# A change to a kernel

A Trainium2 kernel in raw Bass. Each change is traced through the code before it is run; then its result is given, and at the end why.

## The inputs

From the reference program:

~~~python
D_MODEL = 1024
BATCH = 1
SEQ = 256
DEPTH = 1
GRID_W = 64
CTX_LEN = 256
RMS_EPS = 1e-6
N_MOD = 6
NA_HEADS = 8
NA_HEAD_DIM = 64
NA_WIDTH = NA_HEADS * NA_HEAD_DIM
WIN_ROWS = 8
WIN_COLS = 16
NA_QCB = 16
NA_KCB = 32
HG_HEADS = 4
HG_DK = 128
HG_DV = 128
HG_KEY_WIDTH = HG_HEADS * HG_DK
HG_WIDTH = HG_HEADS * HG_DV
HG_CHUNK = 64
GQA_Q_HEADS = 8
GQA_KV_HEADS = 2
GQA_HEAD_DIM = 64
GQA_Q_WIDTH = GQA_Q_HEADS * GQA_HEAD_DIM
GQA_KV_WIDTH = GQA_KV_HEADS * GQA_HEAD_DIM
GQA_BLOCK = 128
ROPE_THETA = 10000.0
N_BRANCHES = 3
BRANCH_W = 512
N_GROUPS = 4
EXPERTS_PER_GROUP = 4
N_EXPERTS = N_GROUPS * EXPERTS_PER_GROUP
TOP_K = 2
EXPERT_HIDDEN = 512
IN_SPLITS = (NA_WIDTH, NA_WIDTH, NA_WIDTH,
             HG_KEY_WIDTH, HG_KEY_WIDTH, HG_KEY_WIDTH, HG_WIDTH, HG_WIDTH,
             GQA_Q_WIDTH, GQA_KV_WIDTH, GQA_KV_WIDTH,
             D_MODEL, D_MODEL, D_MODEL)
kernel_name = 'hybrid_na_hgrn2_gqa_hmoe_dit'
_drawn_inputs = setup_inputs
def setup_inputs(seed: int = 0) -> dict:
    key = jax.random.key(seed)
    ks = iter(jax.random.split(key, 32))
    d = D_MODEL
    def nrm(shape, s):
        return jax.random.normal(next(ks), shape, jnp.float32) * s
    return {
        'x': nrm((BATCH, SEQ, d), 1.0),
        'c': nrm((BATCH, d), 1.0),
        'ctx': nrm((BATCH, CTX_LEN, d), 1.0),
        'c_ctx': nrm((d,), 1.0),
        'w_ada': nrm((DEPTH, d, N_MOD * d), 0.5 * d ** -0.5),
        'b_ada': nrm((DEPTH, N_MOD * d), 0.02),
        'g_mix': 1.0 + nrm((DEPTH, d), 0.1),
        'g_ffn': 1.0 + nrm((DEPTH, d), 0.1),
        'w_in': nrm((DEPTH, d, IN_COLS), d ** -0.5),
        'na_rpb': nrm((DEPTH, NA_HEADS, 2 * WIN_ROWS - 1, 2 * WIN_COLS - 1), 0.1),
        'hg_lb_logits': nrm((DEPTH, 2, HG_KEY_WIDTH), 1.0),
        'hg_norm_g': 1.0 + nrm((DEPTH, HG_DV), 0.1),
        'gqa_qnorm_g': 1.0 + nrm((DEPTH, GQA_HEAD_DIM), 0.1),
        'gqa_knorm_g': 1.0 + nrm((DEPTH, GQA_HEAD_DIM), 0.1),
        'w_branch': nrm((DEPTH, N_BRANCHES, BRANCH_W, d), BRANCH_W ** -0.5),
        'w_out': nrm((DEPTH, d, d), d ** -0.5),
        'w_group_router': nrm((DEPTH, d, N_GROUPS), d ** -0.5),
        'b_group_router': nrm((DEPTH, N_GROUPS), 0.01),
        'w_expert_router': nrm((DEPTH, d, N_EXPERTS), d ** -0.5),
        'b_expert_router': nrm((DEPTH, N_EXPERTS), 0.01),
        'w_exp_gate': nrm((DEPTH, N_EXPERTS, d, EXPERT_HIDDEN), d ** -0.5),
        'w_exp_up': nrm((DEPTH, N_EXPERTS, d, EXPERT_HIDDEN), d ** -0.5),
        'w_exp_down': nrm((DEPTH, N_EXPERTS, EXPERT_HIDDEN, d), EXPERT_HIDDEN ** -0.5),
        'g_final': 1.0 + nrm((d,), 0.1),
    }
def setup_inputs(seed=0):
    import zlib
    import numpy as np
    out = dict(_drawn_inputs(seed))
    spreads = {}
    factors = {'b_ada': 3.642,
     'g_mix': 2.972,
     'na_rpb': 8.0,
     'hg_norm_g': 4.031,
     'gqa_qnorm_g': 8.0,
     'gqa_knorm_g': 8.0,
     'b_group_router': 53.874,
     'b_expert_router': 64.0,
     'g_ffn': 4.481}
    for name, (base, spread) in spreads.items():
        noise = np.random.default_rng([zlib.crc32(name.encode()), seed]).standard_normal(out[name].shape)
        drawn = base * np.exp(spread * noise) if base else spread * noise
        out[name] = jnp.asarray(drawn.astype(out[name].dtype))
    for name, factor in factors.items():
        out[name] = (out[name] * factor).astype(out[name].dtype)
    return out
~~~

## The kernel

This version passes the check below. Parts that the changes do not touch are left out, as marked.

~~~python
import numpy as np
import concourse.bass as bass
from concourse import mybir
from concourse.alu_op_type import AluOpType as ALU
from contextlib import ExitStack
F32 = mybir.dt.float32
I32 = mybir.dt.int32
I8 = mybir.dt.int8
ACT = mybir.ActivationFunctionType
AX = mybir.AxisListType
P = 128
D = 1024
KD = D // P
L = 256
# ... lines 15 to 40 left out
SLOT = 4096
RING = (3, 4, 5, 6, 7, 0, 9, 8, 1, 2, 10)
PASS_SLOTS = ((3, 4), (5, 6), (1, 2))
LAST = PAIRS - 1
STORED = LAST * P
HALVES = 6 * PAIRS
SLOT_OF = [n % FSLOTS for n in range(len(FRONT))]
USES = [len([n for n in range(1, len(FRONT)) if SLOT_OF[n] == s]) for s in range(FSLOTS)]
MIXES = 4
MIX_K = KD // MIXES
def taken(n):
    return n + 1
def earlier(n):
    return [m for m in range(n) if SLOT_OF[m] == SLOT_OF[n]]
def group_fills(name):
    if name in ("ff", "fb", "hi", "nk", "nv"):
        n = 4
    elif name[:2] in ("br",):
        n = 4
    else:
        n = 2
    return [(name, i, "dve" if name[:2] in ("br", "ou") else "act") for i in range(n)]
# ... lines 63 to 69 stand in the diff
LOOP_SUMS = 6
PARTS = 4
PART_K = KD // PARTS
PARTS_AFTER = ("hq", "hg", "hi", "nk", "nq", "nv", "gq", "gkv")
def fill_no(name, i=0):
    return [f[:2] for f in FILLS].index((name, i))
def emptied(n):
    who = FILLS[n][2]
    return who, sum(f[2] == who for f in FILLS[:n + 1])
UNITS = [(k, t, c) for k in ("na", "gq") for t in range(NT) for c in range(4)]
STEPS = len(UNITS)
FILLER = [n for n in range(fill_no("gq"), fill_no("br0"))]
FILLER_AT = {i: [] for i in range(STEPS)}
for _i, _n in enumerate(FILLER):
    FILLER_AT[_i * STEPS // len(FILLER)].append(_n)
G_STEP = [i for i in range(STEPS) if fill_no("gkv", 1) in FILLER_AT[i]][0]
GATE_FILLS = fill_no("gate5", 1)
LEVELS = 8
SHARED = [("mix", g) for g in range(MIXES)] + [("kc", i) for i in range(4)]
# ... lines 89 to 99 left out
def build(nc, d):
    ctx = ExitStack()
    with ctx:
        TOTAL = 56327
        sb = ctx.enter_context(nc.sbuf_tensor("sb", [P, TOTAL], F32))
        banks = [ctx.enter_context(nc.psum_tensor(f"bank{i}", [P, 512], F32)) for i in range(8)]
# ... lines 106 to 108 left out
        pv_bank = banks[7]
        route_bank = (banks[7], banks[6])
        def at(start, *dims):
            n = int(np.prod(dims))
            v = sb[:, start:start + n]
            if len(dims) == 2:
                v = v.rearrange("p (a b) -> p a b", b=dims[1])
            if len(dims) == 3:
                v = v.rearrange("p (a b c) -> p a b c", b=dims[1], c=dims[2])
            return v
        slot = [at(i * SLOT, SLOT) for i in range(9)]
        A0 = FSLOTS * SLOT
# ... lines 121 to 124 left out
        Y = at(A0 + 7168, 8, L)
        X = at(A0 + 9216, 8, L)
        HALF = HGH * L
        probs = at(A0 + 7168, 2, 512)
        probsT = at(A0 + 8192, 2, 512)
        ada_mix = [at(o, KD, 512) for o in (A0, A0 + SLOT, A0 + 2 * SLOT)]
        gkv = at(A0 + 11264, 4, 256)
        B0 = A0 + 3 * SLOT
        hT = at(B0, KD, 2 * L)
        F0 = B0 + 4096
        T_lat = at(F0, 8, L)
        forget = at(F0, 2, 8, L)
        ada_mix.append(at(F0, KD, 512))
        sq = at(F0 + SLOT, KD, 512)
        F_ctx = at(F0 + 2048, 8, L)
        Kc = at(F0 + 4096, 8, L)
        kcn = at(F0 + 6144, 8, L)
        gates = at(F0 + 2048, 3 * KD, L)
        o_sb, o_tmp = at(F0, 4, L), at(F0 + 1024, 4, L)
# ... lines 144 to 149 stand in the diff
        x_nat = at(C0 + 2048, NT, D)
        ada_rows = at(C0 + 2048, 2, 512)
        AT = at(C0 + 4096, 4, 512)
        k_both = at(C0 + 6144, HGH, L)
        k_level = at(A0 + 11264, HGH, L)
        yT = at(C0 + 4096, KD, L)
        g_sq = at(C0 + 4096, 1536)
        g_rot = at(C0 + 5632, NT, 512)
        k_rot = at(C0 + 6656, NT, 128)
        h_sb = at(C0, KD, P)
        g_last = at(C0 + 4096, D)
        he = at(C0 + 5120, EH)
        sl = at(C0 + 5632, EH)
        heT = at(C0 + 6656, KH, P)
        y_sb = at(C0 + 7168, D)
        S0 = at(C0 + 7168, 8, P)
        row2 = at(C0 + 7168, D)
        bT = at(C0 + 8192, 4, L)
        na_q = at(C0 + 9216, 4, L)
        aT = na_q
        slot.append(at(C0 + 8192, SLOT))
# ... lines 171 to 175 left out
        normed, xg, sq_out = at(0, NT, D), at(2048, NT, 512), (at(3072, 1024), slot[9][:, 2048:3072])
        y_back = at(7 * SLOT, 2 * NT, D)
        acc = at(C0 + 8192, NT, D)
# ... lines 179 to 187 left out
        def sm(name):
            o, dims = SM[name]
            return small[:, o:o + int(np.prod(dims))] if len(dims) == 1 else at(E0 + o, *dims)
        ident, ones, slots_iota = sm("ident"), sm("ones"), sm("iota")
        qcos, qsin = keep(128, NT, HD), keep(128, NT, HD)
        kcos, ksin = keep(128, NT, HD), keep(128, NT, HD)
        keep(SLOT // 2 - 6 * NT * HD)
        tail_half = at(E0 + SM["cos"][0], SLOT // 2)
# ... lines 196 to 200 left out
        warm = keep(1)
# ... lines 202 to 206 left out
        ones_now = at(C0 + 768, P)
# ... lines 208 to 222 left out
        spare = keep(NT * D, NT, D)
# ... lines 224 to 226 left out
        ada_sum = {g: at(F0 + 4096 + 512 * i, 512) for i, g in enumerate(ROW_GROUPS)}
# ... lines 228 to 233 left out
        token_rows = ctx.enter_context(nc.sbuf_tensor("token_rows", [P, LAST], I32))
        token_of = keep(NT * NE, NT, NE)
        masks = ctx.enter_context(nc.sbuf_tensor("masks", [P, LEVELS - 1, P], I8))
        passes = ctx.enter_context(nc.sbuf_tensor("passes", [1, 1], I32))
        def sem(name):
            return ctx.enter_context(nc.semaphore(name))
        x_in = [sem(f"x_in{i}") for i in range(4)]
        mix_in, ff_in = [sem(f"mix_in{i}") for i in range(MIXES)], [sem(f"ff_in{i}") for i in range(4)]
        first_in = sem("first_small_in")
        mix_ready, mix_out = sem("mix_ready"), sem("mix_out")
        sq_by = {"act": sem("sq_by_act"), "dve": sem("sq_by_dve")}
        c_in, small_in, bias_in, masks_in, xnat_in, glast_in = [sem(n) for n in (
            "c_in", "small_in", "bias_in", "masks_in", "xnat_in", "glast_in")]
        w_in_ = [sem(f"weights_in{i}") for i in range(SLOTS)]
        w_used = sem("weights_used")
        ada_in, ada_part_used, ada_summed = [sem("ada_in0"), sem("ada_in1")], sem("ada_part_used"), sem("ada_summed")
        fill_ready = sem("fill_ready")
        out_by = {"act": sem("fill_out_act"), "dve": sem("fill_out_dve")}
        shared_ready, shared_out = sem("shared_ready"), sem("shared_out")
# ... lines 253 to 258 stand in the diff
        xy_ready, k_level_ready = sem("xy_ready"), sem("k_level_ready")
        o_sq, o_rec, b_ready = sem("o_sq"), sem("o_rec"), sem("b_ready")
        g_sum, g_root, g_rec, gqa_ready = sem("g_sum"), sem("g_root"), sem("g_rec"), sem("gqa_ready")
        g_tab = sem("g_tab")
        scores_ready, max_ready, exp_ready = sem("scores_ready"), sem("max_ready"), sem("exp_ready")
        norm_ready, pv_ready, pv_out = sem("norm_ready"), sem("pv_ready"), sem("pv_out")
        sig_gates = sem("sig_gates")
        brow_in, row5_in = sem("brow_in"), sem("row5_in")
        row5_ready, row5_out = sem("row5_ready"), sem("row5_out")
        x1_ready, x1_sum, x1_root, xn_ready = sem("x1_ready"), sem("x1_sum"), sem("x1_root"), sem("xn_ready")
        x1_bias_ready, x1_rec = sem("x1_bias_ready"), sem("x1_rec")
        xT_ready = sem("xT_ready")
        xT_out = {"act": sem("xT_out_act"), "dve": sem("xT_out_dve")}
        shift_ready, shift_sum, const_ready = sem("shift_ready"), sem("shift_sum"), sem("const_ready")
        router_ready, gexp_in, gexp_out = sem("router_ready"), sem("gexp_in"), sem("gexp_out")
        member_ready, pos_ready, passes_ready = sem("member_ready"), sem("pos_ready"), sem("passes_ready")
        choice_ready = sem("choice_ready")
        token_of_ready, token_sum, token_rows_ready = sem("token_of_ready"), sem("token_sum"), sem("token_rows_ready")
        rows_cleared = sem("rows_cleared")
# ... lines 278 to 308 left out
        @block.sync
        def _(sp):
            def load(s, row):
                sp.dma_start(slot[s], d["expert_w"][bass.ds(row, 1), :, :].rearrange("a p n -> p (a n)")
                             if not isinstance(row, int) else d["expert_w"][row, :, :]).then_inc(w_in_[s], 16)
            def load_half(q, e, blocks=range(4)):
                n, kind, h = q // 6, q // 2 % 3, q % 2
                s = RING[q % len(RING)]
                a, b = 512 * blocks[0], 512 * (blocks[-1] + 1)
                sp.dma_start(half[s][e][:, a:b], d["expert_w"][6 * n + 3 * e + kind, :, 2048 * h + a:2048 * h + b])\
                  .then_inc(w_in_[s], 16)
            def wait_half_used(q):
                n, kind, h = q // 6, q // 2 % 3, q % 2
                if kind == 2:
                    sp.wait_ge(down_ready, 2 * n + h + 1)
                elif h == 0:
                    sp.wait_ge(half_used, 2 * n + kind + 1)
                else:
                    sp.wait_ge((gate_ready, up_ready)[kind], n + 1)
# ... lines 328 to 337 stand in the diff
                    sp.dma_start(small[:, SMALL_FIRST:SMALL], d["small_w"][:, SMALL_FIRST:SMALL]).then_inc(small_in, 16)
            sp.dma_start(masks[:, :, :], d["level_masks"]).then_inc(masks_in, 16)
            for n, name in enumerate(FRONT):
                if name == "ff":
                    continue
                if earlier(n):
                    sp.wait_ge(w_used, taken(earlier(n)[-1]))
                if name == "gate5":
                    sp.wait_ge(pv_out, 2)
                    load_both(0)
                    load_half(1, 0)
                    sp.wait_ge(shared_out, shared_no("ada", POOLED[LOOP_SUMS - 1]) + 1)
                    load_half(4, 0)
                    sp.wait_ge(gqa_ready, 1)
                    load_half(10, 1)
                cols = SLOT // 2 if name == "gkv" else SLOT
                s = SLOT_OF[n]
                sp.dma_start(slot[s][:, 0:cols], d["front_w"][n, :, 0:cols]).then_inc(w_in_[s], 16)
                if name == "hq":
                    sp.wait_ge(ones_set, 1)
                    for q in range(2 * NT):
                        sp.dma_start(d["y_rows"][q * P:q * P + P, :].rearrange("p (a b) -> p a b", b=256),
                                     zeros.unsqueeze(1).broadcast_to([P, 4, 256])).then_inc(rows_cleared, 16)
# ... lines 361 to 419 left out
        def _(pool):
            steps = [0]
            def link(ins):
                steps[0] += 1
                ins.then_inc(p_step, 1)
                pool.wait_ge(p_step, steps[0])
            pool.wait_ge(small_in, 16)
            for c_, s_, g in ((qcos, qsin, "gqn"), (kcos, ksin, "gkn")):
                gn = sm(g).unsqueeze(1).broadcast_to([P, NT, HD])
                gs = sm(g + "_swapped").unsqueeze(1).broadcast_to([P, NT, HD])
                pool.tensor_tensor(c_, sm("cos"), gn, ALU.mult)
                last = pool.tensor_tensor(s_, sm("sin"), gs, ALU.mult)
            last.then_inc(g_tab, 1)
            pool.wait_ge(c_ready, 1)
            for q in range(PARTS * len(POOLED)):
# ... lines 435 to 441 left out
                link(pool.tensor_tensor(w, w, cvec[:, k0:k0 + PART_K, 0:1].broadcast_to([P, PART_K, 512]), ALU.mult))
# ... lines 443 to 453 left out
            rq = g_ms[:, 0:16].unsqueeze(2).broadcast_to([P, 16, HD])
            rk = g_ms[:, 16:24].rearrange("p (a b) -> p a b", b=2).unsqueeze(3).broadcast_to([P, 4, 2, HD])
# ... lines 456 to 459 left out
            for x, rot, c_, s_, nh in ((gq, g_rot, qcos, qsin, NH), (gkv, k_rot, kcos, ksin, 2)):
                for t in range(NT):
# ... lines 462 to 464 left out
                    for f in range(2):
                        ins = pool.tensor_tensor(rv[:, :, :, f, :], xv[:, :, :, 1 - f, :],
                                                 sv[:, :, f, :].unsqueeze(1).broadcast_to([P, nh, 2, 16]), ALU.mult)
                    link(ins)
                    xh = x[:, t, 0:nh * HD].rearrange("p (h c) -> p h c", c=HD)
                    link(pool.tensor_tensor(xh, xh, c_[:, t, :].unsqueeze(1).broadcast_to([P, nh, HD]), ALU.mult))
                    link(pool.tensor_tensor(x[:, t, 0:nh * HD], x[:, t, 0:nh * HD], rot[:, t, :], ALU.add))
            kx = gkv[:, NT:4, 0:128].rearrange("p t (h c) -> p t h c", c=HD)
            gk = sm("gkn").unsqueeze(1).unsqueeze(1).broadcast_to([P, 2, 2, HD])
            pool.tensor_tensor(kx, kx, gk, ALU.mult).then_inc(gqa_ready, 1)
            pool.wait_ge(rows_cleared, 16 * 2 * NT)
            for n in range(LAST):
                pool.wait_ge(token_rows_ready, 2 * n + 2)
                pool.wait_ge(y_out, 2 * n + 2)
                pool.indirect_dma_start(d["y_rows"][:, :], bass.IndirectOffsetOnAxis(token_rows[:, n:n + 1], 0), y_sb, None,
                                        bounds_check=2 * L - 1, oob_is_err=False).then_inc(y_stored, 16)
            pool.wait_ge(up_ready, LAST)
            pool.wait_ge(y_stored, 16 * LAST)
            for q in range(2 * NT):
                pool.dma_start(y_back[:, q, :], d["y_rows"][q * P:q * P + P, :]).then_inc(y_in[q], 16)
            pool.nop()
        @block.scalar
# ... lines 487 to 507 stand in the diff
                name, i, who = FILLS[n]
                assert who == "act"
                ps = banks[BANK_OF[n]]
                act.wait_ge(fill_ready, n + 1)
                two = ps[:, :].rearrange("p (a b) -> p a b", a=2)
                done = out_by["act"]
                if name in ("ff", "fb"):
                    act.activation(forget[:, :, 4 * (name == "fb") + i, :], two, ACT.Sigmoid).then_inc(done, 1)
                elif name in ("hq", "hg"):
                    raw, sig = (QR, sig_q) if name == "hq" else (bT, sig_g)
                    act.activation(raw[:, 2 * i:2 * i + 2, :], two, ACT.Copy)
                    act.activation(sig[:, 2 * i:2 * i + 2, :], two, ACT.Sigmoid).then_inc(done, 1)
                elif name == "hi":
                    act.activation(v_hg[:, i, :], ps[:, :], ACT.Copy).then_inc(done, 1)
                elif name == "nk":
                    act.activation(na_k[:, i, :], ps[:, :], ACT.Copy).then_inc(done, 1)
                elif name == "nq":
                    act.activation(na_q[:, 2 * i:2 * i + 2, :], two, ACT.Copy, scale=QSCALE).then_inc(done, 1)
                elif name == "nv":
                    if i == 0:
                        act.wait_ge(silu_hg, 2)
                    act.activation(na_v[:, i, :], ps[:, :], ACT.Copy).then_inc(done, 1)
                elif name == "gq":
                    act.activation(gq[:, i, :], ps[:, :], ACT.Copy).then_inc(done, 1)
                elif name == "gkv":
                    act.activation(gkv[:, 2 * i:2 * i + 2, :], two, ACT.Copy).then_inc(done, 1)
                elif name[:4] == "gate":
# ... lines 535 to 537 left out
                    act.activation(gates[:, c:c + 2, :], two, ACT.Copy).then_inc(done, 1)
            def level_keys(v):
# ... lines 540 to 542 left out
                act.activation(dst, two_halves(A0 + 7168, 3 * HALF, m, HALF), ACT.Copy).then_inc(k_level_ready, 1)
# ... lines 544 to 553 left out
            act.activation(o_tmp, o_sb, ACT.Square).then_inc(o_sq, 1)
            fill(fill_no("nv", 3))
            for i in range(2):
                act.wait_ge(shared_ready, shared_no("osq", i) + 1)
                act.activation(o_tmp[:, 2 * i:2 * i + 2, :],
                               shared[shared_no("osq", i) % 2][:, :].rearrange("p (a b) -> p a b", a=2),
                               ACT.Sqrt, bias=sm("eps"), scale=1.0 / P).then_inc(shared_out, 1)
            for i in range(STEPS):
                for e in range(2):
# ... lines 563 to 565 left out
                    act.activation(probs[:, e, :], score[e][:, :], ACT.Exp, bias=nmax[:, 2 * i + e:2 * i + e + 1],
# ... lines 567 to 569 left out
                if i == G_STEP:
                    act.wait_ge(g_sum, 1)
                    act.activation(g_ms, g_ms, ACT.Sqrt, bias=sm("eps"), scale=1.0 / HD).then_inc(g_root, 1)
# ... lines 573 to 576 left out
            act.activation(stat[:, 4:5], sm("eps"), ACT.Sqrt)
            for t in range(NT):
                for i in range(2):
                    u = 2 * t + i
                    cols = slice(512 * i, 512 * i + 512)
                    if u == 3:
                        act.wait_ge(xT_ready, 3)
                        act.activation(xT[1][0].rearrange("p a b -> p (a b)"), shared[0][:, :], ACT.Copy)\
                           .then_inc(xT_out["act"], 1)
                    act.wait_ge(x1_ready, u + 1)
                    act.activation(spare[:, t, cols], x_nat[:, t, cols], ACT.Square, accum_out=x1_part[:, u:u + 1])\
                       .then_inc(x1_sum, 1)
                    act.wait_ge(x1_sum, u + 1)
                    if i == 0:
                        act.activation(x1_bias[:, t:t + 1], x1_part[:, u:u + 1], ACT.Identity, bias=sm("eps"),
                                       scale=1.0 / D).then_inc(x1_bias_ready, 1)
                act.wait_ge(x1_bias_ready, t + 1)
                act.activation(stat[:, t:t + 1], x1_part[:, u:u + 1], ACT.Sqrt, bias=x1_bias[:, t:t + 1],
                               scale=1.0 / D).then_inc(x1_root, 1)
            act.wait_ge(x1_rec, NT)
            act.wait_ge(xT_ready, 2 * NT)
            act.activation(x_nat[:, 1, :], x_nat[:, 1, :], ACT.Copy, scale=x1_inv[:, 1:2]).then_inc(xn_ready, 1)
# ... lines 599 to 604 left out
            def pair(n):
# ... lines 606 to 610 left out
                act.activation(heT, banks[6][:, :].rearrange("p (a b) -> p a b", b=P), ACT.Copy).then_inc(heT_ready, 1)
# ... lines 612 to 615 left out
            def squares(t, i):
                u = 2 * i + t
                return act.activation(sq_out[i][:, 512 * t:512 * t + 512], acc[:, t, 512 * i:512 * i + 512], ACT.Square,
# ... lines 619 to 624 left out
            act.activation(stat[:, 5:6], sm("eps"), ACT.Sqrt)
# ... lines 626 to 629 left out
            act.activation(fin_bias, fin_part[:, 0:NT], ACT.Identity, bias=sm("eps"), scale=1.0 / D)\
               .then_inc(fin_bias_ready, 1)
            for t in range(NT):
# ... lines 633 to 636 left out
                act.activation(stat[:, 2 + t:3 + t], fin_part[:, NT + t:NT + t + 1], ACT.Sqrt, bias=fin_bias[:, t:t + 1],
                               scale=1.0 / D).then_inc(fin_root, 1)
            for t in range(NT):
                act.wait_ge(xg_ready, t + 1)
                act.wait_ge(fin_rec, t + 1)
                act.activation(normed[:, t, 0:512], xg[:, t, :], ACT.Copy, scale=stat[:, 2 + t:3 + t])\
                   .then_inc(fin_by["act"], 1)
        @block.tensor
        def _(pe):
# ... lines 646 to 649 left out
            def fill(n):
# ... lines 651 to 659 left out
                if name in ("fb", "nk"):
                    for k in range(KD):
                        ins = pe.matmul(ps[:, :], lhs(w, k, i * P), hT[:, k, :], start=(k == 0), stop=(k == KD - 1))
                elif name in ("hq", "hg", "nq") or name[:4] == "gate":
                    for c in range(2):
                        for k in range(KD):
                            ins = pe.matmul(ps[:, c * L:(c + 1) * L], lhs(w, k, (2 * i + c) * P), hT[:, k, 0:L],
                                            start=(k == 0), stop=(k == KD - 1))
                elif name in ("hi", "nv", "gq"):
                    for k in range(KD):
                        ins = pe.matmul(ps[:, :], hT[:, k, i * P:(i + 1) * P], w[:, k * 512:(k + 1) * 512],
                                        start=(k == 0), stop=(k == KD - 1))
                elif name == "gkv":
                    for c in range(2):
                        for k in range(KD):
                            t = 2 * i + c
                            ins = pe.matmul(ps[:, c * 256:(c + 1) * 256], hT[:, k, t * P:(t + 1) * P],
                                            w[:, k * 256:(k + 1) * 256], start=(k == 0), stop=(k == KD - 1))
                elif name[:2] == "br":
                    b = int(name[2])
                    src = (aT, bT, cT)[b]
                    for c in range(2):
                        for k in range(4):
                            ins = pe.matmul(ps[:, c * L:(c + 1) * L], lhs(w, k, (2 * i + c) * P, D), src[:, k, :],
# ... lines 684 to 721 left out
            def ctx_keys(parts):
                pe.wait_ge(kc_ready, 1)
                for q in parts:
                    dr, t = q // 2, q % 2
                    ps = take_shared(shared_no("kc", q))
                    for h in range(HGH):
                        ins = pe.transpose(ps[:, h * P:(h + 1) * P], Kc[:, dr * 4 + h, t * P:(t + 1) * P], ident)
# ... lines 729 to 739 left out
            def kc_tile(dr, t, h):
                o = F0 + 6144 + ((dr * 2 + t) * HGH + h) * P
# ... lines 742 to 764 left out
            def turn_gqa():
                pe.wait_ge(gqa_ready, 1)
                for i in range(2):
                    ps = take_shared(shared_no("gqT", i))
                    for r in range(2):
                        for t in range(NT):
                            src = gq[:, t, (2 * i + r) * P:(2 * i + r + 1) * P]
                            ins = pe.transpose(ps[:, r * L + t * P:r * L + (t + 1) * P], src, ident)
                    ins.then_inc(shared_ready, 1)
                ps = take_shared(shared_no("gkT"))
                for t in range(4):
                    ins = pe.transpose(ps[:, t * P:(t + 1) * P], gkv[:, t, 0:P], ident)
                ins.then_inc(shared_ready, 1)
            def ada_turn(g):
# ... lines 779 to 783 left out
                else:
                    for c in range(4):
                        ins = pe.transpose(ps[:, c * P:(c + 1) * P], src[:, c * P:(c + 1) * P], ident)
# ... lines 787 to 796 left out
            def turn_probs(i):
                for e in range(2):
                    pe.wait_ge(norm_ready, 2 * i + e + 1)
                    ps = take_shared(shared_no("pT", 2 * i + e))
                    for c in range(4):
                        ins = pe.transpose(ps[:, c * P:(c + 1) * P], probs[:, e, c * P:(c + 1) * P], ident)
                    ins.then_inc(shared_ready, 1)
            def values(i):
# ... lines 805 to 808 left out
                for j in range(4):
                    for e in range(2):
                        v = na_v[:, j, (2 * c + e) * HD:(2 * c + e + 1) * HD] if kind == "na" else \
                            gkv[:, j, P + e * HD:P + (e + 1) * HD]
                        ins = pe.matmul(pv_bank[e * HD:(e + 1) * HD, c * P:(c + 1) * P], v,
                                        probsT[:, e, j * P:(j + 1) * P], start=(j == 0), stop=(j == 3))
                ins.then_inc(pv_ready, 1)
            def mix(g):
                pe.wait_ge(mix_in[g], 16)
                if g > 1:
                    pe.wait_ge(mix_out, g - 1)
                for k in range(KD):
                    q = 32 * (k % 4)
                    ins = pe.matmul(score[g % 2][q:q + 32, :], cvec[:, k, :], ada_mix[g][:, k, :],
                                    start=(k < 4), stop=(k >= KD - 4))
                ins.then_inc(mix_ready, 1)
            def mix_turn(g):
                pe.wait_ge(mix_out, g + 1)
                ps = take_shared(shared_no("mix", g))
                for c in range(4):
                    ins = pe.transpose(ps[:, c * P:(c + 1) * P], ada_rows[:, g % 2, c * P:(c + 1) * P], ident)
                ins.then_inc(shared_ready, 1)
            pe.wait_ge(ones_set, 1)
            def warm_up(n):
# ... lines 833 to 849 stand in the diff
                if k % 2 == 0:
                    pe.wait_ge(ff_in[k // 2], 16)
                for i in range(4):
                    if (k % MIX_K, i) == (0, 1) and g + 1 < MIXES:
                        mix(g + 1)
# ... lines 855 to 861 stand in the diff
                        ins.then_inc(fill_ready, 1)
            pe.wait_ge(fill_ready, 4)
            pe.sem_inc(w_used, 1)
            pe.wait_ge(small_in, 16)
            for n in range(4, fill_no("hg", 1)):
                fill(n)
            ctx_keys((0, 1))
            fill(fill_no("hg", 1))
            ctx_keys((2, 3))
            for v in range(4):
                level(v)
                fill(fill_no("hi", v))
            for v in range(4, 8):
                level(v)
                fill(fill_no("nk", v - 4))
            ctx_state()
            fill(fill_no("nq", 0))
            across()
            fill(fill_no("nq", 1))
# ... lines 881 to 909 left out
            pe.matmul(pv_bank[:, 64:64 + KD * ROUTES], ones, r_shift.rearrange("p k n -> p (k n)"),
                      start=True, stop=True).then_inc(shift_sum, 1)
            def keep_warm(n):
                for _ in range(n):
                    pe.matmul(banks[2][:, 0:256], ident, small[:, 0:256], start=True, stop=True)
            def turn_tokens(t, h):
# ... lines 916 to 920 left out
                for c in range(4):
                    k = 4 * h + c
                    ins = pe.transpose(shared[h][:, c * P:(c + 1) * P], x_nat[:, t, k * P:(k + 1) * P], ident)
                ins.then_inc(xT_ready, 1)
            def route(t, h):
# ... lines 926 to 933 left out
                for c in range(4):
                    k = 4 * h + c
                    ins = pe.matmul(route_bank[t][:, 0:ROUTES], xT[t][h][:, c, :], sm("router")[:, k, 0:ROUTES],
# ... lines 937 to 956 left out
            pe.matmul(pv_bank[:, 256:288], sm("upto"), member.rearrange("p t n -> p (t n)"), start=True, stop=False)
            pe.matmul(pv_bank[:, 272:288], ones, member[:, 0, :], start=False, stop=True).then_inc(pos_ready, 1)
# ... lines 959 to 990 left out
            def stay_warm(n):
                for _ in range(n):
                    pe.matmul(banks[1][:, :], ident, small[:, 0:512], start=True, stop=True)
# ... lines 994 to 1015 left out
            def turn_hidden(n):
                pe.wait_ge(he_ready, n + 1)
                pe.wait_ge(heT_ready, n)
                for k in range(KH):
                    ins = pe.transpose(banks[6][:, k * P:(k + 1) * P], he[:, k * P:(k + 1) * P], ident)
# ... lines 1021 to 1026 left out
            def turn_weighted(n):
                pe.wait_ge(weighted, n - (LAST - 1))
                pe.wait_ge(cutT_ready, n - LAST)
                for t in range(NT):
                    ins = pe.transpose(banks[7][:, t * P:(t + 1) * P], SW_now[:, t, :], ident)
# ... lines 1032 to 1066 left out
                        gate(n, whole(0))
                        retake(1, n)
                        up(n, whole(1))
                        turn_weighted(n)
                        turn_hidden(n)
                        retake(2, n)
                        for i in range(2):
                            down(n, i, whole(2, 2048 * i))
                        scatter(n)
            pe.nop()
        @block.vector
        def _(dve):
            steps = [0]
            def link(ins):
                steps[0] += 1
                ins.then_inc(v_step, 1)
                dve.wait_ge(v_step, steps[0])
            def shared_wait(n):
                dve.wait_ge(shared_ready, n + 1)
# ... lines 1086 to 1096 stand in the diff
                if g in ROW_GROUPS:
                    r = ROW_GROUPS.index(g)
                    if r == 0:
                        dve.wait_ge(brow_in, 16)
                    dst = row2[:, 512 * r:512 * r + 512]
                    dve.tensor_tensor(dst, ps[:, :], b_rows[:, r, :], ALU.add).then_inc(shared_out, 1)
                else:
                    parts, dst = ps[:, :].rearrange("p (c q) -> p c q", c=4), mod[:, 4 * g:4 * g + 4, 0]
# ... lines 1105 to 1114 stand in the diff
                dve.sem_inc(shared_out, 1)
                both = mod[:, 0:2 * KD, :].rearrange("p (a b) s -> p a b s", a=2)[:, :, ks, :]
                bias = b_ada[:, 0:2 * KD].rearrange("p (a b) -> p a b", a=2)[:, :, ks].unsqueeze(3).broadcast_to([P, 2, MIX_K, 2])
                link(dve.tensor_tensor(both, both, bias, ALU.add))
# ... lines 1119 to 1129 stand in the diff
            dve.wait_ge(lb_ready, 1)
            link(dve.reciprocal(lb_p, lb_e))
            link(dve.tensor_tensor(lb_p, lb_e, lb_p, ALU.mult))
            link(dve.tensor_tensor(lower, lb_p, lb_p, ALU.subtract))
            link(dve.tensor_scalar(span, lower, -1.0, 1.0, ALU.mult, ALU.add))
            for dr in range(2):
                name = ("ff", "fb")[dr]
                for h in range(HGH):
                    j = dr * 4 + h
                    dve.wait_ge(out_by["act"], emptied(fill_no(name, h))[1])
                    ins = dve.tensor_scalar(forget[:, :, j, :], forget[:, :, j, :], span[:, j:j + 1],
                                            lower[:, j:j + 1], ALU.mult, ALU.add)
                link(ins)
                keys = (X if dr else Y)[:, dr * 4:dr * 4 + 4, :]
                link(dve.tensor_scalar(keys, T_lat[:, dr * 4:dr * 4 + 4, :], -1.0, 1.0, ALU.mult, ALU.add))
                dve.tensor_scalar(Kc[:, dr * 4:dr * 4 + 4, :], F_ctx[:, dr * 4:dr * 4 + 4, :], -1.0, 1.0,
                                  ALU.mult, ALU.add)
                for h in range(HGH):
                    j = dr * 4 + h
# ... lines 1149 to 1168 left out
            for q in range(4):
                o = F0 + 6144 + q * 512
# ... lines 1171 to 1173 left out
            def products(v):
                for t in range(NT):
# ... lines 1176 to 1178 left out
                    if v == 0:
                        m = ident.unsqueeze(1).broadcast_to([P, HGH, P])
                        dve.tensor_tensor(dst, ps, m, ALU.mult).then_inc(shared_out, 1)
                    else:
                        m = masks[:, v - 1, :].unsqueeze(1).broadcast_to([P, HGH, P])
                        dve.wait_ge(shared_out, n - 1)
                        dve.copy_predicated(dst, m, ps).then_inc(shared_out, 1)
            def join(v):
# ... lines 1187 to 1192 left out
                left = pairs[:, :, 0:1].broadcast_to([P, nb, m])
                right = pairs[:, :, 1:2].broadcast_to([P, nb, m])
# ... lines 1195 to 1203 left out
            T_of = [at(F0, 2048)]
            for v in range(1, LEVELS):
                size = 2048 >> v
                T_of.append(at(C0 if v % 2 else F0, size))
# ... lines 1208 to 1224 left out
            def o_reciprocal(i):
                dve.wait_ge(shared_out, shared_no("osq", i) + 1)
                half = o_tmp[:, 2 * i:2 * i + 2, :]
                dve.reciprocal(half, half).then_inc(o_rec, 1)
# ... lines 1229 to 1232 left out
            def o_scaled():
                dve.wait_ge(o_rec, 2)
                link(dve.tensor_tensor(o_sb, o_sb, o_tmp, ALU.mult))
                dve.scalar_tensor_tensor(out=bT, in0=o_sb, scalar=sm("hg_g"), in1=bT, op0=ALU.mult, op1=ALU.mult)\
# ... lines 1237 to 1244 left out
            def gqa_norms():
                dve.wait_ge(g_root, 1)
                link(dve.reciprocal(g_ms, g_ms))
# ... lines 1248 to 1261 left out
            def normalise(i):
                dve.wait_ge(exp_ready, 2 * i + 2)
                r = sums[:, 2 * i:2 * i + 2]
                link(dve.reciprocal(r, r))
                for e in range(2):
                    dve.tensor_scalar(probs[:, e, :], probs[:, e, :], r[:, e:e + 1], None, ALU.mult).then_inc(norm_ready, 1)
            def values_out(k):
                dve.wait_ge(pv_ready, 4 * (k + 1))
                dst = (aT if k < 2 else cT)[:, :, (k % 2) * P:(k % 2 + 1) * P]
                dve.tensor_copy(dst, pv_bank[:, :].rearrange("p (c q) -> p c q", c=4)).then_inc(pv_out, 1)
# ... lines 1272 to 1296 left out
            link(dve.tensor_tensor(A_ffn, A_ffn, sm("g_ffn"), ALU.mult))
            routes = sm("router")[:, :, 0:ROUTES]
            dve.tensor_tensor(r_shift, routes, mod[:, 24:32, 0].unsqueeze(2).broadcast_to([P, KD, ROUTES]), ALU.mult)\
               .then_inc(shift_ready, 1)
            dve.wait_ge(shift_ready, 1)
            link(dve.tensor_tensor(routes, routes, A_ffn.unsqueeze(2).broadcast_to([P, KD, ROUTES]), ALU.mult))
# ... lines 1303 to 1318 left out
            link(dve.tensor_reduce(r_const, pv_bank[:, 64:64 + KD * ROUTES].rearrange("p (k n) -> p n k", k=KD), AX.X, ALU.add))
            dve.tensor_tensor(r_const, r_const, sm("router_b"), ALU.add).then_inc(const_ready, 1)
# ... lines 1321 to 1331 left out
            def rstd(t):
                dve.wait_ge(x1_root, t + 1)
                dve.reciprocal(x1_inv[:, t:t + 1], stat[:, t:t + 1]).then_inc(x1_rec, 1)
# ... lines 1335 to 1353 left out
            def wide(v, n):
                return v.unsqueeze(2).broadcast_to([P, NT, n])
# ... lines 1356 to 1365 left out
            first_best(r_sel, r_g, r_gm, sm("rank")[:, NE - NG:NE], r_t, r_sm, NG)
            link(dve.tensor_scalar(r_t, r_sel, -1.0, -NEG, ALU.add, ALU.mult))
            outside = r_t.unsqueeze(3).broadcast_to([P, NT, NG, EPG])
# ... lines 1369 to 1371 left out
            first_best(oh1, r_em, r_m1, sm("rank"), r_et, r_sm, NE)
# ... lines 1373 to 1375 left out
            first_best(oh2, r_em, r_m2, sm("rank"), r_et, r_sm, NE)
            dve.tensor_tensor(member, oh1, oh2, ALU.add).then_inc(member_ready, 1)
            def choices():
# ... lines 1379 to 1386 left out
                dve.scalar_tensor_tensor(out=token_of, in0=oh2, scalar=float(L),
                                         in1=sm("token").unsqueeze(2).broadcast_to([P, NT, NE]), op0=ALU.mult, op1=ALU.add)\
# ... lines 1389 to 1391 left out
            def weights():
# ... lines 1393 to 1396 left out
                link(dve.reciprocal(r_w1, r_w1))
# ... lines 1398 to 1402 left out
            def count_passes():
                dve.wait_ge(pos_ready, 2)
                link(dve.tensor_reduce(count, score[1][:, 288:304], AX.X, ALU.max))
                link(dve.tensor_scalar(over, sm("limits"), count, None, ALU.is_lt))
# ... lines 1407 to 1410 left out
            link(dve.tensor_tensor(posm, pv_bank[:, 256:288].rearrange("p (t n) -> p t n", t=NT), member, ALU.mult))
            def experts_of(v, j):
                return v[:, :, bass.ds(2 * j, 2)].unsqueeze(3).broadcast_to([P, NT, 2, CAP])
            def select(dst, j):
                iota = slots_iota.unsqueeze(1).unsqueeze(1).broadcast_to([P, NT, 2, CAP])
# ... lines 1416 to 1463 left out
            def gathered_back(rows):
                for q in rows:
                    dve.wait_ge(y_in[q], 16)
                    if q >= NT:
                        dve.drain()
# ... lines 1469 to 1471 left out
                dve.drain()
# ... lines 1473 to 1476 left out
            link(dve.tensor_tensor(slot_of, posm, sm("first_slot").unsqueeze(1).broadcast_to([P, NT, NE]), ALU.add))
# ... lines 1478 to 1500 left out
            dve.drain()
# ... lines 1502 to 1512 left out
            with dve.If(n_pass > 1):
                with dve.Fori(1, n_pass) as p:
                    dve.drain()
                    dve.tensor_scalar(posm, posm, -float(CAP), None, ALU.add)
                    dve.drain()
# ... lines 1518 to 1526 left out
                dve.drain()
                dve.sem_inc(later_passes, 1)
                scaled_tokens()
                dve.drain()
            dve.drain()
            dve.sem_inc(xg_ready, NT)
            for t in range(NT):
                dve.wait_ge(fin_root, t + 1)
                dve.reciprocal(stat[:, 2 + t:3 + t], stat[:, 2 + t:3 + t]).then_inc(fin_rec, 1)
# ... lines 1536 to 1540 left out
for _name, *_dims in (("ident", P), ("eps", 1), ("b_ada", 48), ("g_mix", KD),
# ... lines 1542 to 1550 left out
def shape_constants():
# ... lines 1552 to 1561 left out
    return {
        "ident": np.eye(P, dtype=f), "ones": np.ones((P, P), f),
        "upto": (i[:, None] <= i[None, :]).astype(f),
        "iota": np.tile(np.arange(1, CAP + 1, dtype=f), (P, 1)),
        "eps": np.full((P, 1), EPS, f),
# ... lines 1567 to 1594 left out
def down_halves(w):
    return w.reshape(KH, P, 2, 512).transpose(1, 2, 0, 3).reshape(P, SLOT)
def kernel(**inputs):
# ... lines 1598 to 1605 left out
    for name, n in (("nq", 512), ("nk", 512), ("nv", 512), ("hq", 512), ("ff", 512), ("fb", 512), ("hi", 512),
                    ("hg", 512), ("gq", 512), ("gkv", 256), ("gate", 3 * D)):
        part[name] = w_in[:, at_:at_ + n]
        at_ += n
    part["gq"] = part["gq"].reshape(D, 2, NH // 2, HD).transpose(0, 2, 1, 3).reshape(D, NH * HD)
# ... lines 1611 to 1613 left out
    for name in FRONT:
        if name[:4] == "gate":
            s = gate[int(name[4:])]
        elif name == "gkv":
            s = np.zeros((P, SLOT), np.float32)
            s[:, 0:SLOT // 2] = weight_slots(part["gkv"], 256)[0]
        elif name[:2] == "br":
            wb = a["w_branch"][0, int(name[2])]
            if name == "br2":
                wb = wb.reshape(2, NH // 2, HD, D).transpose(1, 0, 2, 3).reshape(BW, D)
            s = weight_slots(wb, D)[0]
# ... lines 1625 to 1630 left out
    wa = a["w_ada"][0][:, 0:2 * D].reshape(KD, P, 2, MIXES, D // MIXES)
    ada_mix = wa.transpose(3, 1, 0, 2, 4).reshape(MIXES, P, SLOT)
# ... lines 1633 to 1648 left out
    arrays = {
        "xcT": xc.T.reshape(KD, P, 2 * L).transpose(1, 0, 2),
        "x_nat": x.reshape(NT, P, D).transpose(1, 0, 2),
# ... lines 1652 to 1654 left out
        "front_w": np.stack(front), "ada_w": ada_parts, "ada_mix": ada_mix, "expert_w": np.stack(experts),
# ... lines 1656 to 1663 left out
    d["out"] = nc.dram_tensor("out", (L, D), F32, kind="ExternalOutput").ap()
    d["y_rows"] = nc.dram_tensor("y_rows", (2 * L, D), F32).ap()
    build(nc, d)
    r = run_bass_kernel_spmd(nc, [arrays], core_ids=[0])
    return r.results[0]["out"].reshape(1, L, D)
~~~

## The check

Each version is built for the chip and then run in the instruction-level simulator with its race detector on. The run must end, and the outputs must be finite and agree with the reference within bounds. A version can fail by a data race, a semaphore race, a deadlock, NaN or inf, wrong values, a read of memory that it has not written, or a refusal by the build. The simulator fills memory that was never written with NaN and refuses most reads of bytes that still belong to an earlier tile. The race detector takes semaphore waits and drains, with what follows from them, as order. Queue order serves between TensorE's matmuls and transposes, except in the row-tile case below; on another engine it does not order a compute instruction's write after an earlier compute instruction's read, whatever the distance. It also counts as data races, when nothing orders them, two engines on one PSUM bank and 32-partition quadrant, reads included; two matmuls from different row tiles of one tiling mode into one bank and quadrant; and two Pool instructions in which different Q7 cores both read or both write the same 16 partitions, the cores being counted from each operand's start partition. A wait on an engine's compute instruction covers its earlier compute instructions. Most reads of SBUF or PSUM bytes last written under another tensor's name are refused, padding included.

## Change 1, to the kernel above

~~~diff
--- before.py
+++ after.py
@@ -63,7 +63,7 @@
 FILLS = [f for g in FRONT if g[:3] != "out" for f in group_fills(g)]
 FILLS += [(f"out{i}", t, "dve") for t in range(NT) for i in range(2)]
 PBANKS = 3
-WARM = (7, 4, 1, 3)
+WARM = (10, 1, 1, 4, 4)
 BANK_OF = [7 if f[:2] == ("ff", 3) else n % PBANKS for n, f in enumerate(FILLS)]
 ROW_GROUPS = (4, 5, 10, 11)
 POOLED = (6, 7, 8, 9, 4, 5, 10, 11)
@@ -144,6 +144,7 @@
         b_rows = at(F0, 2, 512)
         C0 = F0 + 8192
         rstd_row = at(C0, 512)
+        rstd_parts = at(F0 + 2 * SLOT - P, P)
         QR = at(C0 + 1024, 4, L)
         row5 = at(C0 + 1024, D)
         v_hg = at(C0 + 2048, 4, 512)
@@ -253,6 +254,7 @@
         rms_ready, rms_root, c_ready = sem("rms_ready"), sem("rms_root"), sem("c_ready")
         h_ready = sem("h_ready")
         ones_set = sem("ones_set")
+        rms_rec, rms_spread, rstd_ready = sem("rms_rec"), sem("rms_spread"), sem("rstd_ready")
         lb_in, lb_ready = sem("lb_in"), sem("lb_ready")
         silu_hg = sem("silu_hg")
         kc_ready = sem("kc_ready")
@@ -328,10 +330,12 @@
             def load_both(q):
                 for e in range(2):
                     load_half(q, e)
+            sp.dma_start(ada_mix[0].rearrange("p a b -> p (a b)"), d["ada_mix"][0, :, :]).then_inc(mix_in[0], 16)
             for i in range(4):
                 sp.dma_start(hT[:, 2 * i:2 * i + 2, :], d["xcT"][:, 2 * i:2 * i + 2, :]).then_inc(x_in[i], 16)
             for g in range(MIXES):
-                sp.dma_start(ada_mix[g].rearrange("p a b -> p (a b)"), d["ada_mix"][g, :, :]).then_inc(mix_in[g], 16)
+                if g:
+                    sp.dma_start(ada_mix[g].rearrange("p a b -> p (a b)"), d["ada_mix"][g, :, :]).then_inc(mix_in[g], 16)
                 cols = slice(1024 * g, 1024 * g + 1024)
                 sp.dma_start(slot[0][:, cols], d["front_w"][0, :, cols]).then_inc(ff_in[g], 16)
                 if g == 1:
@@ -487,21 +491,26 @@
         def _(act):
             act.dma_start(cvec, d["cvec"]).then_inc(c_in, 16)
             act.dma_start(small[:, 0:SMALL_FIRST], d["small_w"][:, 0:SMALL_FIRST]).then_inc(first_in, 16)
-            for k in range(0, KD, 2):
-                act.wait_ge(x_in[k // 2], 16)
-                act.activation(sq[:, k, :], hT[:, k, :], ACT.Square).then_inc(sq_by["act"], 1)
             act.wait_ge(c_in, 16)
             act.activation(cvec, cvec, ACT.Silu).then_inc(c_ready, 1)
             act.wait_ge(ones_set, 1)
-            act.activation(warm, ones_now[:, 0:1], ACT.Sqrt)
-            act.wait_ge(rms_ready, 1)
-            act.wait_ge(first_in, 16)
-            act.activation(rstd_row, pv_bank[:, :], ACT.Sqrt, bias=sm("eps"), scale=1.0 / D).then_inc(rms_root, 1)
-            for g in range(MIXES):
+            def mix_copy(g):
                 act.wait_ge(mix_ready, g + 1)
                 if g > 1:
                     act.wait_ge(shared_ready, shared_no("mix", g - 2) + 1)
                 act.activation(ada_rows[:, g % 2, :], score[g % 2][:, :], ACT.Copy).then_inc(mix_out, 1)
+            mix_copy(0)
+            for k in range(0, KD, 2):
+                act.wait_ge(x_in[k // 2], 16)
+                act.activation(sq[:, k, :], hT[:, k, :], ACT.Square).then_inc(sq_by["act"], 1)
+            act.activation(warm, ones_now[:, 0:1], ACT.Sqrt)
+            act.wait_ge(rms_ready, 1)
+            act.wait_ge(first_in, 16)
+            act.activation(rstd_parts, pv_bank[:, 0:P], ACT.Sqrt, bias=sm("eps"), scale=1.0 / D).then_inc(rms_root, 1)
+            act.wait_ge(rms_spread, 1)
+            act.activation(rstd_row, pv_bank[:, :], ACT.Copy).then_inc(rstd_ready, 1)
+            for g in range(1, MIXES):
+                mix_copy(g)
             act.wait_ge(lb_in, 1)
             act.activation(lb_e, lb_e, ACT.Exp).then_inc(lb_ready, 1)
             def fill(n):
@@ -833,17 +842,26 @@
                 for _ in range(n):
                     pe.matmul(banks[2][:, 0:256], ones_now, zeros, start=True, stop=True)
             warm_up(WARM[0])
+            pe.wait_ge(c_ready, 1)
+            mix(0)
+            warm_up(WARM[1])
+            pe.wait_ge(first_in, 16)
+            mix_turn(0)
             for k in range(KD):
+                if k % 2 == 0:
+                    warm_up(WARM[2])
                 pe.wait_ge(sq_by["dve" if k % 2 else "act"], k // 2 + 1)
-                ins = pe.matmul(pv_bank[:, :], ones_now, sq[:, k, :], start=(k == 0), stop=(k == KD - 1))
+                for b in range(4):
+                    ins = pe.matmul(pv_bank[32 * b:32 * b + 32, 0:P], ones_now[:, 0:32], sq[:, k, P * b:P * b + P],
+                                    start=(k == 0), stop=(k == KD - 1))
             ins.then_inc(rms_ready, 1)
-            warm_up(WARM[1])
-            pe.wait_ge(c_ready, 1)
-            pe.wait_ge(first_in, 16)
-            mix(0)
-            warm_up(WARM[2])
-            mix_turn(0)
             warm_up(WARM[3])
+            pe.wait_ge(rms_rec, 1)
+            for b in range(4):
+                ins = pe.matmul(pv_bank[:, P * b:P * b + P], ident[:, 32 * b:32 * b + 1].broadcast_to([P, P]), rstd_parts,
+                                start=(b == 0), stop=(b == 3))
+            ins.then_inc(rms_spread, 1)
+            warm_up(WARM[4])
             for k in range(KD):
                 g = k // MIX_K
                 pe.wait_ge(h_ready, k + 1)
@@ -855,7 +873,7 @@
                     if (k % MIX_K, i) == (1, 0) and g + 1 < MIXES:
                         mix_turn(g + 1)
                     if k == 0 and i == 3:
-                        pe.wait_ge(rms_root, 1)
+                        pe.wait_ge(rstd_ready, 1)
                     ins = pe.matmul(banks[BANK_OF[i]][:, :], lhs(slot[0], k, i * P), hT[:, k, :],
                                     start=(k == 0), stop=(k == KD - 1))
                     if k == KD - 1:
@@ -1086,11 +1104,9 @@
                 return shared[n % 2]
             dve.memset(zeros, 0.0)
             dve.memset(ones_now, 1.0).then_inc(ones_set, 1)
-            for k in range(1, KD, 2):
+            def square(k):
                 dve.wait_ge(x_in[k // 2], 16)
                 dve.tensor_tensor(sq[:, k, :], hT[:, k, :], hT[:, k, :], ALU.mult).then_inc(sq_by["dve"], 1)
-            dve.wait_ge(rms_root, 1)
-            link(dve.reciprocal(rstd_row, rstd_row))
             def add_ada(g):
                 n = shared_no("ada", g)
                 ps = shared_wait(n)
@@ -1105,10 +1121,8 @@
                     dve.tensor_reduce(dst, parts, AX.X, ALU.add).then_inc(shared_out, 1)
             b_ada = sm("b_ada")
             dve.wait_ge(first_in, 16)
-            for g in range(MIXES):
+            def mix_vectors(g):
                 ks = slice(MIX_K * g, MIX_K * g + MIX_K)
-                for k in range(KD)[ks]:
-                    dve.tensor_tensor(hT[:, k, :], hT[:, k, :], rstd_row, ALU.mult)
                 parts = shared_wait(shared_no("mix", g))[:, :].rearrange("p (c q s) -> p c s q", c=4, q=4)[:, :, 0:2, :]
                 dve.tensor_reduce(mod[:, ks, :], parts[:, 0:2], AX.X, ALU.add)
                 link(dve.tensor_reduce(mod[:, KD + MIX_K * g:KD + MIX_K * g + MIX_K, :], parts[:, 2:4], AX.X, ALU.add))
@@ -1119,11 +1133,31 @@
                 link(dve.scalar_tensor_tensor(out=A_mix[:, ks, :], in0=mod[:, KD + MIX_K * g:KD + MIX_K * g + MIX_K, :], scalar=1.0,
                                               in1=sm("g_mix")[:, ks].unsqueeze(2).broadcast_to([P, MIX_K, 2]),
                                               op0=ALU.add, op1=ALU.mult))
-                for k in range(KD)[ks]:
+            def normed_rows(g, row):
+                for k in range(MIX_K * g, MIX_K * g + MIX_K):
+                    dve.tensor_tensor(hT[:, k, :], hT[:, k, :], row, ALU.mult)
+            def modulated(g):
+                for k in range(MIX_K * g, MIX_K * g + MIX_K):
                     for s in range(2):
                         ins = dve.tensor_scalar(hT[:, k, s * L:(s + 1) * L], hT[:, k, s * L:(s + 1) * L],
                                                 A_mix[:, k, s:s + 1], mod[:, k, s:s + 1], ALU.mult, ALU.add)
                     ins.then_inc(h_ready, 1)
+            square(1)
+            square(3)
+            mix_vectors(0)
+            square(5)
+            square(7)
+            dve.wait_ge(rms_root, 1)
+            dve.reciprocal(rstd_parts, rstd_parts).then_inc(rms_rec, 1)
+            dve.wait_ge(rms_spread, 1)
+            normed_rows(0, pv_bank[:, :])
+            dve.drain()
+            modulated(0)
+            dve.wait_ge(rstd_ready, 1)
+            for g in range(1, MIXES):
+                normed_rows(g, rstd_row)
+                mix_vectors(g)
+                modulated(g)
             dve.wait_ge(small_in, 16)
             lg = sm("lb")
             dve.tensor_tensor(lb_e, lg, lg, ALU.subtract).then_inc(lb_in, 1)
~~~

### Trace

1. Hunks in order.
 - `WARM` goes from four to five counts; the warm matmuls write `banks[2]`.
 - `rstd_parts = at(F0 + 2 * SLOT - P, P)` is a new 128-column view.
 - Three new semaphores: `rms_rec`, `rms_spread`, `rstd_ready`.
 - The sync queue loads `ada_mix[0]` first.
 - ScalarE moves Silu and `mix_copy(0)` ahead of the squares, takes the root into `rstd_parts` from `pv_bank[:, 0:P]`, then copies all of `pv_bank` to `rstd_row`.
 - TensorE moves `mix(0)` and `mix_turn(0)` ahead of the sums, writes the sums to four 32-partition strips, then spreads them over 512 columns.
 - Fill `i == 3` waits `rstd_ready` instead of `rms_root`.
 - VectorE splits its loop into `square`, `mix_vectors`, `normed_rows`, `modulated`; group 0 reads `pv_bank` directly.

2. Load of `ada_mix[0]`. It still increments `mix_in[0]` by 16 once, because the loop skips `g == 0`. `mix(0)` waits 16. The count is unchanged.

3. Bytes of `rstd_parts`. `sq = at(F0 + SLOT, KD, 512)` covers F0+4096 to F0+8192. `rstd_parts` starts at F0+8192-128, so it is columns 384 to 511 of `sq[:, 7, :]`. Can the ScalarE root overwrite them before TensorE has read them? ScalarE does `act.wait_ge(rms_ready, 1)`, and the increment hangs on the last matmul, which reads k=7, b=3, those very columns. VectorE's write of `sq[:, 7, :]` is ordered through `sq_by["dve"]` reaching 4. `rstd_row` starts at C0 = F0+8192, so the two do not overlap, and `ada_mix[3]` ends at F0+4096. Closed by the `rms_ready` wait.

4. The sums. For each k, four matmuls have lhsT `ones_now[:, 0:32]` (128 by 32) and moving `sq[:, k, P*b:P*b+P]`, into `pv_bank[32b:32b+32, 0:128]`. The outputs are four column tiles in four quadrants, all with 128 contraction rows, so no two row tiles meet. Do the starts clear one another? The Trainium skill's PSUM page says a clearing matmul clears the bank over the quadrants it writes only, so the four groups are independent. After k=7 every row of strip b holds the sum for tokens 128b to 128b+127. The root uses `scale=1.0 / D` and all 128 partitions are written. Sound.

5. The spread. lhsT is `ident[:, 32b:32b+1].broadcast_to([P, P])`, so out[m, n] = `rstd_parts[32b, n]`, put in columns 128b to 128b+127. With b=0, row 0 gives tokens 0 to 127; b=3, row 96, gives 384 to 511. `start=(b == 0)` clears the whole bank over four quadrants; b=1 to 3 find clear bits in their columns and overwrite. Values are right. `ident` is covered by `first_in`, already waited on by TensorE. Is the overwrite of `pv_bank` ordered after ScalarE's root read? VectorE waits `rms_root`, does the reciprocal and raises `rms_rec`, and TensorE waits `rms_rec`. Yes, transitively.

6. Deadlock question around the early mix. TensorE `mix(0)` needs `mix_in[0]` and `c_ready`; ScalarE gives `c_ready` from `c_in` alone. `mix_turn(0)` needs `mix_out` 1, which `mix_copy(0)` gives before any square. VectorE does squares 1 and 3, then `mix_vectors(0)` waits for that turn, then squares 5 and 7. TensorE has turned group 0 before asking for any square, so no cycle forms. `mix(1)` sits at k=0, i=1 and needs `h_ready` 1, which `modulated(0)` gives; `mix_copy(1)` comes after ScalarE's `rstd_row` copy. `mix_turn(1)` at k=1, i=0 needs `h_ready` 2, also from group 0. Then group 1's `mix_vectors` can proceed. The ordering ends.

7. VectorE reading what it wrote itself. `reciprocal` on `rstd_parts` is followed by no VectorE reader. `normed_rows(0, ...)` writes `hT[:, 0:2, :]`, then `dve.drain()` precedes `modulated(0)`. For g = 1 to 3, the links in `mix_vectors(g)` wait on later VectorE instructions, and such a wait covers the earlier `normed_rows`. `A_mix` ends in a link. For `hT`, TensorE squares' and ScalarE squares' reads of the old rows precede `rms_ready`, hence `rms_root`. Ordered.

8. Who uses `pv_bank` after the spread? ScalarE:
 `act.wait_ge(rms_spread, 1)`
 `act.activation(rstd_row, pv_bank[:, :], ACT.Copy).then_inc(rstd_ready, 1)`
 VectorE:
 `dve.wait_ge(rms_spread, 1)`
 `normed_rows(0, pv_bank[:, :])`
 with two multiplies, k=0 and k=1, each taking `pv_bank[:, :]` as its second input. One PSUM input and one SBUF input is legal for VectorE. The question is whether anything orders the ScalarE read against the two VectorE reads. Both wait for the same value of `rms_spread`. VectorE's `dve.wait_ge(rstd_ready, 1)` stands after `modulated(0)`, too late for k=0 and k=1. ScalarE waits nothing from VectorE between `rms_root` and the copy; `rms_rec` precedes the reads. So the ScalarE read and two VectorE reads of banks[7], all four quadrants, are unordered.

9. Does being reads only excuse this? No: the Trainium skill's PSUM page lists ScalarE-read with VectorE-read on one bank and quadrant among the pairs that raise a collision and return wrong data, and the check states that reads are included. Both engines are released together by `rms_spread`, so they actually overlap in time.

10. The remaining place: fill i=3 writes `banks[7]` again (`BANK_OF` gives 7 for ("ff", 3)). `h_ready` 1 comes after the drain behind VectorE's reads, and `rstd_ready` covers ScalarE's copy. That write is ordered against both readers; the pair of readers themselves is not.

11. Weighing. Arithmetic, bytes, counts and progress hold on the printed lines. The fault is the pair in step 8: `act.activation(rstd_row, pv_bank[:, :], ...)` beside `normed_rows(0, pv_bank[:, :])`, with no ordering on any schedule. It lies in the first stage, before any output. The bodies of `take_shared` and part of `mix_turn` are left out and are not needed for it. The forecast is a data race by PSUM bank conflict on bank 7 between ScalarE and VectorE.

Verdict before the run: it fails with a data race (chance of passing: 4 in 100).

### Result

The version failed with a data race.

~~~text
PsumBankConflict: PSUM bank conflict (core 0): Activation READ(bank7) and the earlier DVE READ(bank7) both use PSUM bank 7, partitions 0-31, and nothing orders them: the earlier instruction is DVE instruction #13 and engine Activation is only synchronized with DVE instructions through #11.
Prior Instruction I-3570 : DVE TensorTensor out=[dt.float32@sb_set+25088:[[56327, 128], [1, 512]]] in=[dt.float32@sb_set+25088:[[56327, 128], [1, 512]], dt.float32@bank7_set:[[512, 128], [1, 512]]] op=AluOpType.mult 
Current Instruction I-738 : ACT Activation wait:S[rms_spread]>=1 out=[dt.float32@sb_set+36864:[[56327, 128], [1, 512]]] in=[dt.float32@bank7_set:[[512, 128], [1, 512]], 0, 1, 0] func=ActivationFunctionType.Copy  update:S[rstd_ready]++1
~~~

## Trying a fix

Step 8 found this fault: ACT's Copy I-738 is the `rstd_row` copy, DVE instruction #13 (I-3570) a multiply of `normed_rows(0, pv_bank[:, :])`. ACT's order reaches only DVE #11. Making ACT wait `h_ready` 1, raised behind the drain, keeps group 0's direct PSUM read first.

~~~diff
--- before.py
+++ after.py
@@ -508,5 +508,5 @@
             act.wait_ge(first_in, 16)
             act.activation(rstd_parts, pv_bank[:, 0:P], ACT.Sqrt, bias=sm("eps"), scale=1.0 / D).then_inc(rms_root, 1)
-            act.wait_ge(rms_spread, 1)
+            act.wait_ge(h_ready, 1)
             act.activation(rstd_row, pv_bank[:, :], ACT.Copy).then_inc(rstd_ready, 1)
             for g in range(1, MIXES):
~~~

The first `h_ready` increment follows both bank-7 multiplies and `dve.drain()`, and VectorE had already waited `rms_spread`, so the copy is ordered after the spread and both reads. No cycle forms: `modulated(0)` needs nothing of that copy, and TensorE stops for `rstd_ready` only at `i == 3`. Fill 3 still waits for the copy. The remaining risk is a second fault in left-out lines, such as Pool work released earlier by `c_ready`. Chance of passing: 85 in 100.

The patched version passed the check.

The pass confirms that the bank-7 reads are now ordered and that no second fault shows under the checker; the patched version was not run on a chip. The patch cures the fault. It gives up the overlap of the copy with the k=0 part of `modulated(0)`, which needs no such order. An increment carried by the `dve.drain()` would order the two reads before the copy without that extra order; that form was not run. The forecast's Pool risk was a guess at left-out lines.

## Why change 1 failed

The deciding rule, that reads by two engines on one PSUM bank and quadrant collide, comes from the check's text and the Trainium skill's PSUM page; by that page's measurements a chip run whose reads overlap would be harmed. Before the change ScalarE alone read the sums in `pv_bank`, and VectorE worked from `rstd_row` in SBUF after `rms_root`.

The trace in hindsight. Steps 8 and 9 decided it. Step 7 is false in "TensorE squares'": the odd rows are squared by VectorE's `square(k)`, and TensorE's sums read `sq`, not the old rows of `hT`. The order it claims still holds, because TensorE waits for both `sq_by` semaphores before it raises `rms_ready`. Step 9's "they actually overlap in time" goes beyond the evidence: the message says only that nothing orders them, and no timing is shown. Step 6 took the body of `take_shared`, which is left out, as harmless. Step 11 is false in that part of `mix_turn` is left out: `mix_turn` is printed whole. The patched version's pass supports steps 4 to 6 and 10 under the checker.

To carry over. When a change lets a second engine read a PSUM bank that another engine also reads, look for a wait or a chain of waits that orders the two reads where they share a quadrant, because two engines' reads of one bank and quadrant can collide just as a read and a write can.
